# A change to a kernel

A Trainium2 kernel in Tile. Each change is traced through the code before it is run; then its result is given, and at the end why.

## The inputs

From the reference program:

~~~python
D_MODEL = 1024
BATCH = 1
SEQ = 256
DEPTH = 2
GRID_W = 64
CTX_LEN = 256
HEAD_DIM = 64
A_HEADS = 8
A_KV_HEADS = 2
B_HEADS = 8
NB_KH_MAX = 8
NB_KW = 16
C_HEADS = 16
C_KV_HEADS = 2
C_WINDOW = 128
Q_BLOCK = 128
D_FF = 2816
CONV_W = 3
ROPE_THETA = 10000.0
LN_EPS = 1e-5
RMS_EPS = 1e-6
NEG = -1e30
DN_ALPHA = (2 * DEPTH) ** 0.25
DN_BETA = (8 * DEPTH) ** -0.25
N_EVEN = (DEPTH + 1) // 2
N_ODD = DEPTH // 2
A_Q = A_HEADS * HEAD_DIM
A_KV = A_KV_HEADS * HEAD_DIM
B_W = B_HEADS * HEAD_DIM
EVEN_IN = A_Q + 2 * A_KV + 3 * B_W
EVEN_MIX = A_Q + B_W
C_Q = C_HEADS * HEAD_DIM
C_KV = C_KV_HEADS * HEAD_DIM
ODD_IN = C_Q + 2 * C_KV
ODD_MIX = C_Q
CHUNK = 64
EPS = 1e-6
MLA_HEADS = 6
MLA_Q_RANK = 256
MLA_KV_RANK = 128
MLA_NOPE = 64
MLA_ROPE = 32
MLA_V = 64
DIFF_HEADS = 6
DIFF_QK = 32
DIFF_V = 2 * DIFF_QK
CH_HEADS = 4
CH_HD = 64
CH_LEFT = 8
CH_BAND = (CH_LEFT + 1) * CHUNK
REL_MAX = 256
N_REL = REL_MAX + CHUNK
MLA_WIDTH = MLA_HEADS * MLA_V
DIFF_WIDTH = DIFF_HEADS * DIFF_V
def setup_inputs(seed=0):
    out = dict(first_inputs(seed))
    for name, value in second_inputs(seed + 1).items():
        if name != "x":
            out[name + "_2"] = value
    return out
def setup_inputs(seed=0):
    import zlib
    import numpy as np
    out = dict(_drawn_inputs(seed))
    spreads = {}
    factors = {'ev_q_gain': 8.0,
     'ev_k_gain': 8.0,
     'ev_rpb': 8.0,
     'od_sink': 8.0,
     'ffn_conv_b': 6.391,
     'attn_norm_2': 4.201,
     'mla_q_norm_2': 8.0,
     'mla_kv_norm_2': 6.359,
     'diff_norm_2': 32.078,
     'mla_out_norm_2': 23.999,
     'chunk_out_norm_2': 26.579,
     'ffn_norm_2': 7.429,
     'ffn_conv_b_2': 6.984,
     'final_norm_2': 26.992}
    for name, (base, spread) in spreads.items():
        noise = np.random.default_rng([zlib.crc32(name.encode()), seed]).standard_normal(out[name].shape)
        drawn = base * np.exp(spread * noise) if base else spread * noise
        out[name] = __import__('jax').numpy.asarray(drawn.astype(out[name].dtype))
    for name, factor in factors.items():
        out[name] = (out[name] * factor).astype(out[name].dtype)
    return out
~~~

## The kernel

This version passes the check below. Parts that the changes do not touch are left out, as marked.

~~~python
import math
from contextlib import ExitStack
import numpy as np
import concourse.bass as bass
import concourse.tile as tile
from concourse import mybir
from concourse._compat import with_exitstack
F32 = mybir.dt.float32
F32R = mybir.dt.float32r
I32 = mybir.dt.int32
AF = mybir.ActivationFunctionType
ALU = mybir.AluOpType
AX = mybir.AxisListType
P = 128
DM = 1024
KC = 8
DFF = 2816
NFF = 22
ALPHA = 4.0 ** 0.25
NEGM = -1e30
def host_constants():
    t = np.arange(256)
    row, col = (t // 64).astype(np.float32), (t % 64).astype(np.float32)
    half = 32
    inv = (np.float32(10000.0) ** (-np.arange(0, half, 2, dtype=np.float32) / np.float32(half))).astype(np.float32)
    ar, ac = row[:, None] * inv, col[:, None] * inv
    ang = np.concatenate([ar, ar, ac, ac], -1).astype(np.float32)
# ... lines 28 to 46 left out
    once[:, 0:256] = np.tile(mb[::-1], (2, 4))
# ... lines 48 to 53 left out
def kernel_body(ctx: ExitStack, tc: tile.TileContext, I, out, dbg=None):
    nc = tc.nc
    dbg = dbg or {}
    const = ctx.enter_context(tc.tile_pool(name="const", bufs=1))
    stream = ctx.enter_context(tc.tile_pool(name="stream", bufs=1))
    stat = ctx.enter_context(tc.tile_pool(name="stat", bufs=1))
    ring = ctx.enter_context(tc.tile_pool(name="ring", bufs=1))
    psum = ctx.enter_context(tc.tile_pool(name="psum", bufs=1, space=bass.MemoryType.PSUM))
    uid = [0]
    def nm(s):
        uid[0] += 1
        return f"{s}{uid[0]}"
    nwork = {}
    work_pool = [None, None]
    def work_phase(**bufs):
        if work_pool[0] is not None:
            work_pool[0].close()
        nwork.clear()
        nwork.update(bufs)
        work_pool[0] = ExitStack()
        work_pool[1] = work_pool[0].enter_context(tc.tile_pool(name=nm("work"), bufs=1, reuse_waits="tile"))
    def wtile(tag, shape, dt):
        return work_pool[1].tile([P] + list(shape), dt, tag=tag, bufs=nwork[tag], name=nm(tag))
    ctx.callback(lambda: work_pool[0] and work_pool[0].close())
    def bt(shape, dt=F32):
        return wtile("b", shape, dt)
    def mt(shape, dt=F32):
        return wtile("m", shape, dt)
    def sm(shape, dt=F32):
        return wtile("s", shape, dt)
    def at(shape, dt=F32R):
        return stream.tile([P] + list(shape), dt, tag="a", bufs=8, name=nm("a"))
    def xt():
        return stream.tile([P, DM], F32, tag="x", bufs=4, name=nm("x"))
    def st(n):
        return stat.tile([P, n], F32, tag="st", bufs=36, name=nm("st"))
    BANKS = dict(acc=4, t=3, o=1)
    def pt(tag="t"):
        tag = "acc" if tag == "s" else tag
        return psum.tile([P, 512], F32, tag=tag, bufs=BANKS[tag], name=nm("ps_" + tag))
    first = ExitStack()
    const1 = first.enter_context(tc.tile_pool(name="const1", bufs=1))
    work_phase(b=5, kb=4, vb=2, pd=2, bb=2, bh=2, xr=2, s=7)
    def ct(shape, dt=F32, name="c", pool=None):
        return (pool or const).tile([P] + list(shape), dt, name=name, tag=name)
    def c1(shape, dt=F32, name="c"):
        return ct(shape, dt, name, const1)
    DVE, ACT, POOL = mybir.EngineType.DVE, mybir.EngineType.Activation, mybir.EngineType.Pool
    def ordered(*engines):
        return tc.manual_schedule(engines=set(engines))
    turn = [0]
    def ev(o, i, act=1, dve=1):
        turn[0] += 1
        if turn[0] % (act + dve) < act:
            nc.scalar.copy(o, i)
        else:
            nc.vector.tensor_copy(o, i)
    def TT(o, a, b, op, e=None):
        (e or nc.vector).tensor_tensor(o, a, b, op=op)
    def STT(o, a, s, b, op0, op1):
        nc.vector.scalar_tensor_tensor(o, a, s, b, op0=op0, op1=op1)
    def f(x):
        return x.bitcast(F32)
    nload, last_load = [0], [None]
    RING = dict(r=3, h=4, l=4)
    def araw(shape):
        return ring.tile([P] + shape, F32, tag="wa", bufs=2, name=nm("wa"))
    def wload(src, r0, nr, c0, w):
        nload[0] += 1
        def new(c, dt):
            if nload[0] % 5 == 0 and "uh" in nwork:
                return wtile("u" + c, [nr, w], dt)
            return ring.tile([P, nr, w], dt, tag="w" + c, bufs=RING[c], name=nm("w" + c))
        raw, hi, lo = new("r", F32), new("h", F32R), new("l", F32R)
        last_load[0] = nc.sync.dma_start(raw, src[r0:r0 + P * nr, c0:c0 + w].rearrange("(k p) f -> p k f", p=P))
        nc.scalar.copy(hi, raw)
        TT(lo, raw, f(hi), ALU.subtract, nc.gpsimd if nload[0] % 4 == 0 else None)
        return hi, lo
    class ActT:
        def __init__(self, nkc, T):
            self.T, self.npk = T, 512 // T
            self.tiles = [at([self.npk, 2, T]) for _ in range((nkc + self.npk - 1) // self.npk)]
        def hi(self, kc, sl=slice(None)):
            return self.tiles[kc // self.npk][:, kc % self.npk, 0, sl]
        def lo(self, kc, sl=slice(None)):
            return self.tiles[kc // self.npk][:, kc % self.npk, 1, sl]
    def tok(t):
        return slice(t * P, (t + 1) * P)
    def prod_tok(act, nkc, src, c0, w, toks, use):
        per = max(1, min(nkc, 1024 // w))
        while nkc % per:
            per -= 1
        toks = list(toks)
        steps = list(range(0, nkc, per))
        wts = {}
        for t0 in range(0, len(toks), 2):
            ps = {t: pt("acc") for t in toks[t0:t0 + 2]}
            for k0 in steps:
                if t0 == 0:
                    wts[k0] = wload(src, k0 * P, per, c0, w)
                if k0 in steps[:-2]:
                    prod_part(act, nkc, ps, k0, per, *wts[k0], w)
            for t in ps:
                for k0 in steps[-2:]:
                    prod_part(act, nkc, {t: ps[t]}, k0, per, *wts[k0], w)
                use(t, ps[t])
    def prod_part(act, nkc, ps, k0, per, hi, lo, w):
            for t in ps:
                for k in range(per):
                    kc = k0 + k
                    ah, al = act.hi(kc, tok(t)), act.lo(kc, tok(t))
                    nc.tensor.matmul(ps[t][:, :w], ah, hi[:, k, :], start=(kc == 0), stop=False)
                    nc.tensor.matmul(ps[t][:, :w], ah, lo[:, k, :], start=False, stop=False)
                    nc.tensor.matmul(ps[t][:, :w], al, hi[:, k, :], start=False, stop=(kc == nkc - 1))
    keep = ct([288], F32, "keep")
    nc.sync.dma_start(keep, I["k_keep"])
    ident = keep[:, 0:128]
    perm128 = keep[:, 128:256]
    invf = keep[:, 256:272]
    nhalf = keep[:, 272:273]
    kfirst = c1([416], F32, "kfirst")
    nc.sync.dma_start(kfirst, I["k_first"])
    cosT = kfirst[:, 0:128].rearrange("p (b d) -> p b d", b=2)
    sinT = kfirst[:, 128:256].rearrange("p (b d) -> p b d", b=2)
    perm64 = kfirst[:, 256:384]
    selcol = kfirst[:, 384:416]
    def rsqrt(o, v):
        n = v.shape[-1]
        nc.gpsimd.tensor_tensor(o, v, nhalf if n == 1 else nhalf.to_broadcast([P, n]), op=ALU.pow)
    def tr(o, i, n=P):
        nc.tensor.transpose(o, i, ident[:n, :n])
    xin = []
    crows = sm([128])
    nc.sync.dma_start(crows[0:8, :], I["c"].rearrange("o (k p) -> (o k) p", p=P))
    nc.sync.dma_start(crows[8:16, :], I["c_ctx"].rearrange("(k p) -> k p", p=P))
    for t in range(4):
        x = xt()
        src = I["x"] if t < 2 else I["ctx"]
        nc.sync.dma_start(x, src[0, (t % 2) * P:(t % 2 + 1) * P, :])
        xin.append(x)
    cTw = c1([KC, 64], F32, "cTw")
    nc.gpsimd.memset(cTw, 0.0)
    ps = pt()
    tr(ps[:, 0:16], crows[0:16, :], 16)
# ... lines 198 to 203 left out
    def cols(dst, rows, n):
        r = sm([128])
        o = 0
        for a in rows:
            k = a.shape[0]
            nc.sync.dma_start(r[o:o + k, :], a)
            o += k
        assert o == n, (o, n)
        p_ = pt()
        tr(p_[:, 0:n], r[0:n, :], n)
        nc.vector.tensor_copy(dst, p_[:, 0:n])
    def r128(a, pat):
        return a.rearrange(pat, p=P)
    adab = c1([96], F32, "adab")
    cols(adab, [r128(I["ada_b"], "l (k p) -> (l k) p")], 96)
    lncol = c1([64], F32, "lncol")
    cols(lncol, [r128(I["ln_g"], "l s (k p) -> (l s k) p"), r128(I["ln_b"], "l s (k p) -> (l s k) p")], 64)
    lngc = lncol[:, 0:32].rearrange("p (a k) -> p a k", k=8)
    lnbc = lncol[:, 32:64].rearrange("p (a k) -> p a k", k=8)
    gates = c1([DM], F32, "gates")
    nc.gpsimd.memset(gates, 0.0)
    for l in range(2):
        for gi, kind in enumerate((2, 5)):
            r = 2 * (2 * l + gi)
            nc.sync.dma_start(
                gates[r:r + 2, :], I["ada_b"][l:l + 1, kind * DM:(kind + 1) * DM].to_broadcast([2, DM]))
    mcol = c1([2, 4, 8, 2], F32, "mcol")
    KIND = {0: 0, 1: 1, 3: 2, 4: 3}
    def ada_chunk(l, n, bank="acc"):
        kind, quarter = n // 4, n % 4
        gi = 2 * l + (0 if kind == 2 else 1) if kind in (2, 5) else 0
        sh = 32 - 2 * gi
        raws = []
        for q in range(2):
            raw = araw([4, 256])
            nc.sync.dma_start(raw, I["ada_w"][l, q * 512:q * 512 + 512, n * 256:n * 256 + 256]
                              .rearrange("(k p) f -> p k f", p=P))
            raws.append(raw)
        p_ = pt(bank)
        for q in range(2):
            for j in range(4):
                nc.tensor.matmul(p_[32 * j:32 * j + 32, 0:256], cTw[:, 4 * q + j, sh:sh + 32], raws[q][:, j, :],
                                 start=(q == 0), stop=(q == 1))
        if kind in (2, 5):
            g = gates[:, quarter * 256:quarter * 256 + 256]
            TT(g, p_[:, 0:256], g, ALU.add)
            return
        a = sm([256])
        nc.scalar.copy(a, p_[:, 0:256])
        p2 = pt()
        for i in range(2):
            tr(p2[:, i * P:(i + 1) * P], a[:, i * P:(i + 1) * P])
        red = st(4)
        nc.vector.tensor_reduce(
            red.rearrange("p (f c) -> p f c", c=2),
            p2[:, 0:256].rearrange("p (f j c) -> p f c j", f=2, j=4)[:, :, 0:2, :], axis=AX.X, op=ALU.add)
        b0 = 48 * l + kind * 8 + quarter * 2
        STT(mcol[:, l, KIND[kind], quarter * 2:quarter * 2 + 2, :], red.rearrange("p (f c) -> p f c", c=2),
            1.0 if kind in (1, 4) else 0.0,
            adab[:, b0:b0 + 2].unsqueeze(2).to_broadcast([P, 2, 2]), ALU.add, ALU.add)
    def bcast_gate(l, gi, who, tag="b"):
        r = 2 * (2 * l + gi) + who
        sel = sm([P])
        nc.vector.tensor_copy(sel, selcol[:, r:r + 1].to_broadcast([P, P]))
        g = wtile(tag, [DM], F32)
        for half in range(2):
            p_ = pt()
            nc.tensor.matmul(p_, sel, gates[:, half * 512:half * 512 + 512], start=True, stop=True)
            ev(g[:, half * 512:half * 512 + 512], p_)
        return g
    GB = c1([3, 2, 8, 2], F32, "GB")
    def make_gb(idx, lnrow, l, ks, kb):
        g_, b_ = lngc[:, lnrow, :], lnbc[:, lnrow, :]
        gb = g_.unsqueeze(2).to_broadcast([P, 8, 2])
        bb = b_.unsqueeze(2).to_broadcast([P, 8, 2])
        s1, sh = mcol[:, l, ks], mcol[:, l, kb]
        TT(GB[:, idx, 0], s1, gb, ALU.mult)
        TT(GB[:, idx, 1], s1, bb, ALU.mult)
        TT(GB[:, idx, 1], GB[:, idx, 1], sh, ALU.add)
    def actT_piece(dst, pairs, affine, t0, k2):
        sl = slice(t0, t0 + 256)
        p_ = pt()
        pv = p_.rearrange("p (k t) -> p k t", k=2)
        for kk in range(2):
            for i, x in enumerate(pairs):
                kc = 2 * k2 + kk
                tr(pv[:, kk, i * P:(i + 1) * P], x[:, kc * P:(kc + 1) * P])
        if affine(0)[1] is None:
            for kk in range(2):
                kc = 2 * k2 + kk
                m, _ = affine(kc)
                nc.scalar.mul(dst.hi(kc, sl), pv[:, kk], m)
                STT(dst.lo(kc, sl), pv[:, kk], m, f(dst.hi(kc, sl)), ALU.mult, ALU.subtract)
            return lambda: None
        tf = sm([2, 256])
        m, a = affine(2 * k2)
        nc.scalar.activation(tf[:, 0], pv[:, 0], AF.Identity, bias=a, scale=m)
        m, a = affine(2 * k2 + 1)
        nc.vector.tensor_scalar(tf[:, 1], pv[:, 1], m, a, op0=ALU.mult, op1=ALU.add)
        def split():
            if dst.npk == 2:
                nc.scalar.copy(dst.tiles[k2][:, :, 0, :], tf)
                TT(dst.tiles[k2][:, :, 1, :], tf, f(dst.tiles[k2][:, :, 0, :]), ALU.subtract)
            else:
                for kk in range(2):
                    kc = 2 * k2 + kk
                    nc.scalar.copy(dst.hi(kc, sl), tf[:, kk])
                    TT(dst.lo(kc, sl), tf[:, kk], f(dst.hi(kc, sl)), ALU.subtract)
        return split
    def to_actT(dst, pairs, affine, t0=0):
        split = None
        with ordered(DVE, ACT):
            for k2 in range(4):
                nxt = actT_piece(dst, pairs, affine, t0, k2)
                if split:
                    split()
                split = nxt
            split()
    xT = ActT(8, 512)
    W = I["ev_w_in"][0]
    acc0 = {t: pt("acc") for t in (2, 3, 0, 1)}
    for quarter in range(4):
        for kind in range(2):
            ada_chunk(0, 4 * kind + quarter, "o")
        for w in range(2):
            actT_piece(xT, xin[2 * w:2 * w + 2],
                       lambda kc: (mcol[:, 0, 1, kc, w:w + 1], mcol[:, 0, 0, kc, w:w + 1]), 256 * w, quarter)()
        hi, lo = wload(W, quarter * 256, 2, 0, 384)
        prod_part(xT, 8, acc0, 2 * quarter, 2, hi, lo, 384)
    fillers = [(0, n) for n in range(8, 24)] + [(1, n) for n in range(24)]
    def filler(n=1, bank="acc"):
        for _ in range(n):
            if fillers:
                ada_chunk(*fillers.pop(0), bank)
    maskB = c1([256], F32, "maskB")
    nc.sync.dma_start(maskB, I["k_once"][:, 0:256])
    maskW = c1([2, 256], F32R, "maskW")
    cm = ct([384], F32R, "cm")
    for dst, o, w in ((maskW.rearrange("p b k -> p (b k)"), 256, 512), (cm, 768, 384)):
        r_ = sm([w])
        nc.sync.dma_start(r_, I["k_once"][:, o:o + w])
        nc.scalar.copy(dst, r_)
    ident_r = ct([P], F32R, "ident_r")
# ... lines 347 to 349 left out
    def stack_split(stage, src, nh, scale, hi_first):
        o = 0 if hi_first else 64
        hi, lo = stage[:, :, o:o + 64], stage[:, :, 64 - o:128 - o]
        nc.scalar.mul(hi, src, scale)
        STT(lo, src, scale, f(hi), ALU.mult, ALU.subtract)
    def k_split(nh, src, scale):
        d, lo = sm([nh, 128], F32R), sm([nh * 64], F32R)
        nc.scalar.mul(d.rearrange("p h (a d) -> p h a d", a=2), src.unsqueeze(2).to_broadcast([P, nh, 2, 64]), scale)
        STT(lo.rearrange("p (h d) -> p h d", d=64), src, scale, f(d[:, :, 0:64]), ALU.mult, ALU.subtract)
        return d, lo
    def k_transposed(src, nh, kk_dst, klo_dst, scale=1.0):
        d, lo = k_split(nh, src, scale)
        p_ = pt()
        for i in range(nh):
            tr(p_[:, i * P:(i + 1) * P], f(d[:, i, :]))
        pv = p_.rearrange("p (h q) -> p h q", q=P)
        for dst, a, b in kk_dst:
            ev(dst, pv[:, a:b, :])
        p_ = pt()
        for i in range(nh // 2):
            tr(p_[:, i * P:(i + 1) * P], f(lo[:, i * P:(i + 1) * P]))
        ev(klo_dst, p_[:, 0:nh // 2 * P].rearrange("p (h q) -> p h q", q=P))
    def transposes(pd, nk, heads_n):
        nkb = nk // P
        res = []
        per = 4 // nkb
        for h0 in range(0, heads_n, per):
# ... lines 377 to 383 left out
            d = sm([512])
            ev(d[:, 0:w], p_[:, 0:w])
            for i, h in enumerate(hs):
                res.append(d[:, i * nkb * P:(i + 1) * nkb * P].rearrange("p (k q) -> p k q", k=nkb))
        return res
    def pv_pair(ops, col, pts, vs):
        nkb = pts[0].shape[1]
        for kb in range(nkb):
            for s in range(2):
                nc.tensor.matmul(ops[64 * s:64 * s + 64, col:col + P], vs(s, kb), pts[s][:, kb, :],
                                 start=(kb == 0), stop=(kb == nkb - 1))
    def o_to_tok(ops, npair, rs, dst):
        w = npair * P
        u = sm([512])
        ev(u[:, :w], ops[:, :w])
        p_ = pt()
        for i in range(npair):
            tr(p_[:, i * P:(i + 1) * P], u[:, i * P:(i + 1) * P])
        TT(dst.rearrange("p (h d) -> p h d", d=64), p_[:, :w].rearrange("p (h d) -> p h d", d=64),
           rs.unsqueeze(2).to_broadcast([P, 2 * npair, 64]), ALU.mult)
    class HeadsT:
        def __init__(self, nt, halves):
            self.tiles = {(t, hf): new() for t in range(nt) for hf, new in enumerate(halves)}
        def half(self, t, hf):
            return self.tiles[t, hf].rearrange("p (k a t) -> p k a t", k=4, a=2)
        def hi(self, kc, sl):
            return self.half(sl.start // P, kc // 4)[:, kc % 4, 0, :]
        def lo(self, kc, sl):
            return self.half(sl.start // P, kc // 4)[:, kc % 4, 1, :]
    def o_norm(ops, npair, rs, dst):
        w = npair * P
        r = sm([w])
        nc.vector.tensor_copy(r.rearrange("p (h d) -> p h d", d=64), rs.unsqueeze(2).to_broadcast([P, 2 * npair, 64]))
        p_ = pt()
        for i in range(npair):
            tr(p_[:, i * P:(i + 1) * P], r[:, i * P:(i + 1) * P])
        u, v = sm([w]), sm([npair, P])
        nc.scalar.copy(u, p_[:, :w])
        TT(v, ops[:, :w].rearrange("p (k t) -> p k t", t=P), u.rearrange("p (k t) -> p k t", t=P), ALU.mult)
        nc.scalar.copy(dst[:, :, 0, :], v)
        TT(dst[:, :, 1, :], v, f(dst[:, :, 0, :]), ALU.subtract)
    gain = c1([2, 64], F32, "gain")
    nc.sync.dma_start(gain[:, 0, :], I["ev_q_gain"].to_broadcast([P, 64]))
    nc.sync.dma_start(gain[:, 1, :], I["ev_k_gain"].to_broadcast([P, 64]))
    def rope(dst, src, nh, t, alloc):
        c = cosT[:, t, :].unsqueeze(1).to_broadcast([P, nh, 64])
        tmp = alloc([nh, 64])
        sv = src.rearrange("p h (a b i) -> p h a b i", a=2, b=2)
        tv = tmp.rearrange("p h (a b i) -> p h a b i", a=2, b=2)
        sn = sinT[:, t, :].rearrange("p (a b i) -> p a b i", a=2, b=2)
        for b in range(2):
            TT(tv[:, :, :, b, :], sv[:, :, :, 1 - b, :],
               sn[:, :, b, :].unsqueeze(1).to_broadcast([P, nh, 2, 16]), ALU.mult, nc.gpsimd if b else nc.vector)
        TT(dst, src, c, ALU.mult)
        TT(dst, dst, tmp, ALU.add)
# ... lines 439 to 442 left out
    def norm_rope(t, h0, nh, p_):
        e1 = sm([nh, 64])
        ev(e1, p_[:, 0:nh * 64].rearrange("p (h d) -> p h d", d=64))
        sq = sm([nh, 64])
        nc.scalar.square(sq, e1)
        ss = st(nh)
        nc.vector.tensor_reduce(ss, sq, axis=AX.X, op=ALU.add)
        v_ = st(nh)
        nc.vector.tensor_scalar(v_, ss, 1.0 / 64, 1e-6, op0=ALU.mult, op1=ALU.add)
        rs = st(nh)
        rsqrt(rs, v_)
        for k, a, b in ((0, 0, min(nh, 8 - h0)), (1, 8 - h0, nh)):
            if a < b:
                nc.gpsimd.tensor_tensor(e1[:, a:b], e1[:, a:b], gain[:, k:k + 1].to_broadcast([P, b - a, 64]), op=ALU.mult)
        TT(e1, e1, rs.unsqueeze(2).to_broadcast([P, nh, 64]), ALU.mult)
        if t < 2:
            qn = sm([nh, 64])
# ... lines 460 to 462 left out
    def q_stage(t, qn, heads_):
        n = len(heads_)
        sq_ = wtile("pd", [n, 128], F32R)
        for i0, i1, first in ((0, sum(h < 4 for h, _ in heads_), True), (sum(h < 4 for h, _ in heads_), n, False)):
            if i0 == i1:
                continue
# ... lines 469 to 472 left out
            a = heads_[i0][0] % 4
            ev(qA[t // 2, 0 if first else 1][:, a:a + i1 - i0, tok(t % 2)],
               p_[:, 0:(i1 - i0) * P].rearrange("p (h q) -> p h q", q=P))
    def use_a0(t, p_):
        qn = norm_rope(t, 0, 6, p_)
        q_stage(t, qn, [(h, h) for h in range(6)])
    def use_a1(t, p_):
        ev(vA[:, t, :], p_[:, 256:384])
        qn = norm_rope(t, 6, 4, p_)
        q_stage(t, qn, [(6, 0), (7, 1)])
        k_transposed(qn[:, 2:4], 2, [(kkA[:, :, tok(t)], 0, 2)], kloA[:, tok(t)].unsqueeze(1))
    for t, p_ in acc0.items():
        use_a0(t, p_)
    filler()
    prod_tok(xT, 8, W, 384, 384, (2, 3, 0, 1), use_a1)
    filler()
    yT = HeadsT(4, [lambda: stream.tile([P, DM], F32R, tag="x", bufs=4, name=nm("y")), lambda: at([DM])])
    def attn_l0(qb, pairs, score, v_of, dst):
# ... lines 491 to 495 left out
        for i0 in range(0, n, per):
# ... lines 497 to 500 left out
            banks = [pt("s"), pt("s")]
            view = lambda i: banks[i % 2][:, (i // 2) * nk:(i // 2) * nk + nk]
            for i, h in enumerate(hs_):
                score(h, view(i), slice(k0, k0 + nk))
            for i in range(2):
                nc.vector.tensor_reduce(nmx[:, i * per:(i + 1) * per], banks[i].rearrange("p (h k) -> p h k", h=per),
                                        axis=AX.X, op=ALU.max, negate=True)
            for i in range(nh):
                j = (i % 2) * per + i // 2
# ... lines 510 to 512 left out
            for ip in range(per):
                pv_pair(ops, (i0 + ip) * P, pts[2 * ip:2 * ip + 2],
                        lambda s, kb: v_of(hs_[2 * ip + s], k0 // P + kb))
        rs = st(2 * n)
        nc.vector.reciprocal(rs, rsum)
        o_norm(ops, n, rs, dst)
    def project_b(g):
        qk = []
        for kind in range(2):
            wts = [wload(W, k * 512, 4, 768 + 512 * kind + 256 * g, 256) for k in range(2)]
            for pr in range(2):
# ... lines 524 to 531 left out
                nc.scalar.mul(d[:, 0, :], p_, sc)
                STT(d[:, 1, :], p_, sc, f(d[:, 0, :]), ALU.mult, ALU.subtract)
                qk.append(d)
        v = wtile("vb", [4, 256], F32)
        prod_tok(xT, 8, W, 1792 + 256 * g, 256, (2, 3, 0, 1), lambda t, p_: ev(v[:, t, :], p_[:, 0:256]))
        return qk[0:2], qk[2:4], v
    def load_bias(g, qb, pr):
        bb = wtile("bb", [2, 256], F32)
        for ql in range(2):
            for h in range(2):
                base = I["ev_rpb"][0, 4 * g + 2 * pr + h]
                src = bass.AP(base.tensor, base.offset + (7 - 2 * qb - ql) * 31 - 48, [[1, 64], [31, 4], [1, 64]])
                with tc.issue_after(last_load[0].ins):
                    nc.sync.dma_start(bb[64 * ql:64 * ql + 64, h, :].rearrange("p (a b) -> p a b", a=4), src)
        nc.gpsimd.tensor_tensor(bb, bb, maskB.unsqueeze(1).to_broadcast([P, 2, 256]), op=ALU.add)
        d = wtile("bh", [2, 2, 256], F32R)
        nc.scalar.copy(d[:, 0], bb)
        nc.gpsimd.tensor_tensor(d[:, 1], bb, f(d[:, 0]), op=ALU.subtract)
        return d
    def attend_a(qb):
        def score(h, o, ks):
            q, hs, k = qA[qb // 2, h // 4][:, h % 4, tok(qb % 2)], 64 * (h // 4), h // 4
            nc.tensor.matmul(o, q, kkA[:, k, ks], start=True, stop=False)
            nc.tensor.matmul(o, q[hs:hs + 64], kloA[hs:hs + 64, ks], start=False, stop=True)
        attn_l0(qb, [(0, 1), (2, 3), (4, 5), (6, 7)], score,
                lambda h, kb: vA[:, kb, (h // 4) * 64:(h // 4) * 64 + 64], yT.half(qb, 0))
    def attend_b(qb, g, qs, ks_, v):
        bias = {pr: load_bias(g, qb, pr) for pr in range(2)} if qb < 2 else None
        def score(h, o, ks):
            pr, hs = h // 2, 64 * (h % 2)
            q, k = qs[pr][hs:hs + 64, :, tok(qb)], ks_[pr][hs:hs + 64, :, ks]
            nc.tensor.matmul(o, q[:, 0, :], k[:, 0, :], start=True, stop=False)
            nc.tensor.matmul(o, q[:, 0, :], k[:, 1, :], start=False, stop=False)
            nc.tensor.matmul(o, q[:, 1, :], k[:, 0, :], start=False, stop=bias is None)
            if bias:
                nc.tensor.matmul(o[:, 0:256], perm64_r, bias[pr][:, 0, h % 2, :], start=False, stop=False)
                nc.tensor.matmul(o[:, 0:256], perm64_r, bias[pr][:, 1, h % 2, :], start=False, stop=True)
        attn_l0(qb, [(0, 1), (2, 3)], score, lambda h, kb: v[:, kb, h * 64:h * 64 + 64],
                yT.half(qb, 1)[:, 2 * g:2 * g + 2])
    b0 = project_b(0)
    filler(2)
# ... lines 573 to 583 left out
    def bcrow(a):
        g = bt([DM])
        nc.sync.dma_start(g, a.to_broadcast([P, DM]))
        return g
    def ln_token(halves, xres, gate):
        tt = bt([DM])
        stats = stat.tile([P, 2, 6], F32, tag="bn", bufs=4, name=nm("bn"))
        for hh in range(2):
# ... lines 592 to 605 left out
    def ln_res(xh, lg, lb, e=None, o=None):
        r = xt() if o is None else o
        e = e or nc.gpsimd
        e.tensor_tensor(r, xh, lg, op=ALU.mult)
        e.tensor_tensor(r, r, lb, op=ALU.add)
        return r
# ... lines 612 to 614 left out
        wr = r128(I[cw][l], "j (k p) -> (j k) p")
        cols(taps[:, li, 0:128], [wr[0:128, :]], 128)
        cols(taps[:, li, 128:176], [wr[128:132, :], r128(I[cb][l:l + 1], "o (k p) -> (o k) p")], 48)
    def ffn_up(li, T, act, wup, s, causal):
# ... lines 619 to 652 left out
        for a, g in zip(accs["a"], accs["g"]):
# ... lines 654 to 658 left out
            nc.scalar.copy(h[:, 0], th)
            TT(h[:, 1], th, f(h[:, 0]), ALU.subtract)
            for k in range(npk):
                res.append(lambda part, t, h=h, k=k: h[:, part, k * T + t * P:k * T + (t + 1) * P])
        return res
    def ffn(li, T, act, wup, wdn, causal, before_last=None, last=None):
        if T == 256:
# ... lines 666 to 690 left out
            return acc
        parts = [(0, 6), (6, 12), (12, 18), (18, 22)]
        hs = {}
        ysb = [bt([DM]) for _ in range(4)]
        def down_part(ip):
            f0, f1 = parts[ip]
            for hf in range(2):
                sl = slice(hf * 512, hf * 512 + 512)
# ... lines 699 to 707 left out
                for t in range(4):
                    if ip == 0:
                        ev(ysb[t][:, sl], acc[t])
                    else:
                        TT(ysb[t][:, sl], acc[t], ysb[t][:, sl], ALU.add)
        def down_last(use):
            f0, f1 = parts[-1]
            wts = {(hf, f2): wload(wdn, f2 * P, 2, hf * 512, 512) for hf in range(2) for f2 in range(f0, f1, 2)}
            for pair in ((2, 3), (0, 1)):
                acc = {(t, hf): pt("acc") for t in pair for hf in range(2)}
                for (t, hf), o in acc.items():
                    for ff in range(f0, f1):
                        hi, lo = wts[hf, f0 + (ff - f0) // 2 * 2]
                        k, h = (ff - f0) % 2, hs[ff]
                        nc.tensor.matmul(o, h(0, t), hi[:, k, :], start=(ff == f0), stop=False)
                        nc.tensor.matmul(o, h(0, t), lo[:, k, :], start=False, stop=False)
                        nc.tensor.matmul(o, h(1, t), hi[:, k, :], start=False, stop=(ff == f1 - 1))
                use(pair, acc)
        for ip, (f0, f1) in enumerate(parts):
            for s in range(f0 // 2, f1 // 2):
                hs[2 * s], hs[2 * s + 1] = ffn_up(li, T, act, wup, s, causal)
                if 0 < s < 9:
                    filler(1, "t")
            if ip == len(parts) - 1:
                down_last(lambda pair, acc: last(ysb, pair, acc))
                break
            down_part(ip)
            for f0_ in range(f0, f1):
                hs.pop(f0_)
            if ip == len(parts) - 2:
                make_gb(1, 1, 1, 1, 0)
                before_last(ysb)
    g2 = [bcast_gate(0, 0, w, "kb") for w in range(2)]
    def x_half(t, hf):
        x = wtile("xr", [512], F32)
        src = I["x"] if t < 2 else I["ctx"]
        nc.sync.dma_start(x, src[0, (t % 2) * P:(t % 2 + 1) * P, hf * 512:hf * 512 + 512])
        return x
    Wo = I["ev_w_out"][0]
    tts = [xt() for _ in range(4)]
    bns = [stat.tile([P, 2, 6], F32, tag="bn", bufs=4, name=nm("bn")) for _ in range(4)]
    def ln_half(tt, bn, src, hf, gate, x):
        sl = slice(hf * 512, hf * 512 + 512)
        TT(tt[:, sl], src, gate[:, sl], ALU.mult)
        STT(tt[:, sl], x, ALPHA, tt[:, sl], ALU.mult, ALU.add)
        nc.vector.bn_stats(bn[:, hf, :], tt[:, sl])
    def ln_finish(tt, bn):
        mv = st(2)
        nc.vector.bn_aggr(mv, bn)
        ve = st(1)
        nc.vector.tensor_scalar(ve, mv[:, 1:2], 1e-5, None, op0=ALU.add)
        rs = st(1)
        rsqrt(rs, ve)
        nmr = st(1)
        STT(nmr, mv[:, 0:1], -1.0, rs, ALU.mult, ALU.mult)
        nc.scalar.activation(tt[:, 0:512], tt[:, 0:512], AF.Identity, bias=nmr, scale=rs)
        nc.vector.tensor_scalar(tt[:, 512:1024], tt[:, 512:1024], rs, nmr, op0=ALU.mult, op1=ALU.add)
    xT = ActT(8, 512)
    x1 = {}
    for w in (1, 0):
        pair = (2 * w, 2 * w + 1)
        for hf in range(2):
            prod_tok(yT, 8, Wo, hf * 512, 512, pair,
                     lambda t, p_: ln_half(tts[t], bns[t], p_, hf, g2[t // 2], x_half(t, hf)))
        with ordered(DVE):
            for t in pair:
                ln_finish(tts[t], bns[t])
        to_actT(xT, [tts[t] for t in pair],
                lambda kc: (GB[:, 0, 0, kc, w:w + 1], GB[:, 0, 1, kc, w:w + 1]), t0=256 * w)
    work_phase(ur=1, uh=1, ul=1, b=14, s=8)
    lg, lb = bcrow(I["ln_g"][0, 0:1, :]), bcrow(I["ln_b"][0, 0:1, :])
    for t in (2, 3, 0, 1):
        x1[t] = ln_res(tts[t], lg, lb, o=tts[t])
    if "x1" in dbg:
        for t in range(4):
            nc.sync.dma_start(dbg["x1"][t], x1[t])
    g5 = [bcast_gate(0, 1, w) for w in range(2)]
    x2in = xT
    xT = ActT(8, 512)
    x2 = []
    bns = [stat.tile([P, 2, 6], F32, tag="bn", bufs=4, name=nm("bn")) for _ in range(4)]
    def residual(ysb):
        for t in (2, 3, 0, 1):
            nc.gpsimd.tensor_tensor(ysb[t], ysb[t], g5[t // 2], op=ALU.mult)
            STT(ysb[t], x1[t], ALPHA, ysb[t], ALU.mult, ALU.add)
    def norm_pair(ysb, pair, acc):
        w = pair[0] // 2
        if w == 0:
            lg, lb = bcrow(I["ln_g"][0, 1:2, :]), bcrow(I["ln_b"][0, 1:2, :])
        with ordered(DVE, POOL):
            for t in pair:
                for hf in range(2):
                    sl = slice(hf * 512, hf * 512 + 512)
                    tmp = sm([512])
                    TT(tmp, acc[t, hf], g5[w][:, sl], ALU.mult)
                    TT(ysb[t][:, sl], ysb[t][:, sl], tmp, ALU.add)
                    nc.vector.bn_stats(bns[t][:, hf, :], ysb[t][:, sl])
                ln_finish(ysb[t], bns[t])
            if w == 0:
                x2.extend(ln_res(ysb[t], lg, lb) for t in pair)
        to_actT(xT, [ysb[t] for t in pair],
                lambda kc: (GB[:, 1, 0, kc, w:w + 1], GB[:, 1, 1, kc, w:w + 1]), t0=256 * w)
    ffn(0, 512, x2in, I["ffn_w_up"][0], I["ffn_w_down"][0], False, residual, norm_pair)
    if "x2" in dbg:
        for t in range(2):
            nc.sync.dma_start(dbg["x2"][t], x2[t])
    work_phase(ur=1, uh=1, ul=1, b=11, s=8)
    late = ctx.enter_context(tc.tile_pool(name="late", bufs=1, side="right"))
    def cl(shape, dt=F32, name="c"):
        return ct(shape, dt, name, late)
    W = I["od_w_in"][0]
    vv = sm([4, 128])
    kk1 = bt([2, 512], F32R)
    klo1 = sm([512], F32R)
    def use_kv(t, p_):
        e1 = sm([2, 64])
        nc.scalar.copy(e1, p_[:, 0:128].rearrange("p (h d) -> p h d", d=64))
        ev(vv[:, t, :], p_[:, 128:256])
        if t < 2:
            r = sm([2, 64])
            rope(r, e1, 2, t, sm)
            e1 = r
        k_transposed(e1, 2, [(kk1[:, :, tok(t)], 0, 2)], klo1[:, tok(t)].unsqueeze(1))
    prod_tok(xT, 8, W, 1024, 256, (2, 3, 0, 1), use_kv)
    sinkb = c1([16], F32, "sinkb")
    nc.sync.dma_start(sinkb, I["od_sink"].to_broadcast([P, 16]))
    yT = HeadsT(2, [lambda: at([DM])] * 2)
    qg = []
    def project_q(g):
        qs = [bt([4, 256], F32R) for _ in range(2)]
        qg.append(qs)
        def use(t, p_):
            e1 = sm([8, 64])
            nc.scalar.copy(e1, p_.rearrange("p (h d) -> p h d", d=64))
            r = sm([8, 64])
            rope(r, e1, 8, t, sm)
            sq_ = bt([8, 128], F32R)
            stack_split(sq_, r, 8, 0.125, g == 0)
            for h0 in (0, 4):
                p2 = pt()
                for i in range(4):
                    tr(p2[:, i * P:(i + 1) * P], f(sq_[:, h0 + i, :]))
                ev(qs[h0 // 4][:, :, tok(t)], p2.rearrange("p (h q) -> p h q", h=4))
        prod_tok(xT, 8, W, g * 512, 512, range(2), use)
    project_q(0)
    project_q(1)
    for g in range(2):
        qs = qg[g]
        hs = 64 * g
        for qb in range(2):
            ops = pt("o")
            rsum = st(8)
            for ip in range(4):
# ... lines 861 to 863 left out
                for s in range(2):
                    h = 2 * ip + s
                    q = qs[h // 4][:, h % 4, tok(qb)]
                    nc.tensor.matmul(views[s], q, kk1[:, g, :], start=True, stop=False)
                    nc.tensor.matmul(views[s], q[hs:hs + 64], klo1[hs:hs + 64, :], start=False, stop=False)
                    nc.tensor.matmul(views[s][:, 0:256], ident_r, maskW[:, qb, :], start=False, stop=True)
                    nc.vector.tensor_reduce(mx[:, s:s + 1], views[s], axis=AX.X, op=ALU.max)
                sk = sinkb[:, g * 8 + 2 * ip:g * 8 + 2 * ip + 2]
                TT(mx, mx, sk, ALU.max)
# ... lines 873 to 880 left out
                pts = transposes(pd, 512, 2)
                pv_pair(ops, ip * P, pts, lambda s, kb: vv[:, kb, g * 64:g * 64 + 64])
                filler(1 if len(fillers) > 4 else 0)
            rs = st(8)
            nc.vector.reciprocal(rs, rsum)
            o_norm(ops, 4, rs, yT.half(qb, g))
    g2 = bcast_gate(1, 0, 0)
    make_gb(2, 2, 1, 3, 2)
    tts = [bt([DM]) for _ in range(2)]
    bns = [stat.tile([P, 2, 6], F32, tag="bn", bufs=4, name=nm("bn")) for _ in range(2)]
    for hf in range(2):
        prod_tok(yT, 8, I["od_w_out"][0], hf * 512, 512, range(2),
                 lambda t, p_: ln_half(tts[t], bns[t], p_, hf, g2, x2[t][:, hf * 512:hf * 512 + 512]))
    lg, lb = bcrow(I["ln_g"][1, 0:1, :]), bcrow(I["ln_b"][1, 0:1, :])
    xT = ActT(8, 256)
    x1 = []
    with ordered(DVE, POOL):
        for t in range(2):
            ln_finish(tts[t], bns[t])
        x1.extend(ln_res(tts[t], lg, lb) for t in range(2))
    to_actT(xT, tts, lambda kc: (GB[:, 2, 0, kc, 0:1], GB[:, 2, 1, kc, 0:1]))
    b2 = cl([54], F32, "b2")
    R = lambda n, pat: r128(I[n], pat)
# ... lines 904 to 907 left out
    posi = sm([256], I32)
    nc.sync.dma_start(posi, I["positions_2"].to_broadcast([P, 256]))
    posf = sm([256])
    nc.vector.tensor_copy(posf, posi)
    pci = late.tile([P, 2], I32, tag="pci", name="pci")
    nc.sync.dma_start(pci, I["positions_2"].rearrange("o (b p) -> p (o b)", p=P), allow_slow_non_contiguous=True)
    pcf = st(2)
    nc.vector.tensor_copy(pcf, pci)
# ... lines 916 to 920 left out
    MAGIC = 12582912.0
    nc.vector.tensor_scalar(kq, ang, float(np.float32(1.0 / (2 * math.pi))), MAGIC, op0=ALU.mult, op1=ALU.add)
    nc.vector.tensor_scalar(kq, kq, MAGIC, None, op0=ALU.subtract)
    c1 = 6.28125
    c2 = float(np.float32(2 * math.pi - c1).view(np.uint32) & np.uint32(0xFFFFF000)) if False else 0.0019350051879882812
# ... lines 926 to 937 left out
    dist = sm([384])
    nc.vector.tensor_scalar(dist[:, 0:128], posf[:, 0:128], pcf[:, 0:1], None, op0=ALU.subtract)
    nc.vector.tensor_scalar(dist[:, 128:384], posf, pcf[:, 1:2], None, op0=ALU.subtract)
    STT(dist, dist, -1.0, dist, ALU.mult, ALU.max)
    dbias_t = late.tile([P, 6, 384], F32, name="dbias", tag="dbias")
# ... lines 943 to 946 left out
    lam4 = sm([2, 4, 32])
    nc.sync.dma_start(lam4, I["diff_lambda_2"].rearrange("l a d -> (l a d)").unsqueeze(0).to_broadcast([P, 256])
                        .rearrange("p (l a d) -> p l a d", l=2, a=4))
    lp = sm([2, 2, 32])
    l2 = lam4.rearrange("p l (a b) d -> p l a b d", b=2)
    TT(lp, l2[:, :, :, 0, :], l2[:, :, :, 1, :], ALU.mult)
    ls = st(4)
    nc.vector.tensor_reduce(ls.rearrange("p (l a) -> p l a", l=2), lp, axis=AX.X, op=ALU.add)
    le = st(4)
    nc.scalar.activation(le, ls, AF.Exp)
    nlam = cl([2], F32, "nlam")
    LI = [0.8 - 0.6 * math.exp(-0.3 * l) for l in range(2)]
    for l in range(2):
        STT(nlam[:, l:l + 1], le[:, 2 * l + 1:2 * l + 2], -LI[l], le[:, 2 * l:2 * l + 1], ALU.add, ALU.subtract)
    GB2 = cl([2, 8], F32, "GB2")
    TT(GB2[:, 0], lngc[:, 3, :], b2[:, 0:8], ALU.mult)
    TT(GB2[:, 1], lnbc[:, 3, :], b2[:, 0:8], ALU.mult)
    acc = ffn(1, 256, xT, I["ffn_w_up"][1], I["ffn_w_down"][1], False)
# ... lines 965 to 967 left out
    with ordered(DVE, POOL):
        for t in range(2):
            tt = bt([DM])
            bn = stat.tile([P, 2, 6], F32, tag="bn", bufs=4, name=nm("bn"))
            for hf in range(2):
                ln_half(tt, bn, acc[t, hf], hf, g5, x1[t][:, hf * 512:hf * 512 + 512])
            ln_finish(tt, bn)
            xhat.append(tt)
        x.append(ln_res(xhat[0], lg, lb))
    xT = ActT(8, 256)
    to_actT(xT, xhat, lambda kc: (GB2[:, 0, kc:kc + 1], GB2[:, 1, kc:kc + 1]))
    x.append(ln_res(xhat[1], lg, lb, nc.vector))
    if "x3" in dbg:
        for t in range(2):
            nc.sync.dma_start(dbg["x3"][t], x[t])
    work_pool[0].close()
    work_pool[0] = None
    first.close()
    work_phase(ur=1, uh=1, ul=1, b=12, m=5, s=6)
    def rms_stat(src_list, width):
        n = len(src_list)
        ss = st(n)
        for i, s in enumerate(src_list):
            junk = bt([width])
            nc.scalar.activation(junk, s, AF.Square, accum_out=ss[:, i:i + 1])
        v_ = st(n)
        nc.vector.tensor_scalar(v_, ss, 1.0 / width, 1e-6, op0=ALU.mult, op1=ALU.add)
        rs = st(n)
        rsqrt(rs, v_)
        return rs
    def rms_tok(x_):
        rs = rms_stat([x_], DM)
        o = bt([DM])
        nc.vector.tensor_scalar(o, x_, rs, None, op0=ALU.mult)
        return o
    SM = 96.0 ** -0.5
    SD = 32.0 ** -0.5
    for l in range(2):
        W = I["w_in_2"][l]
        if l:
            xT = ActT(8, 256)
            to_actT(xT, x, lambda kc: (b2[:, l * 8 + kc:l * 8 + kc + 1], None))
        rx, rxd, rx8 = [], [], []
        for t in range(2):
            rx.append(rms_stat([x[t]], DM))
            rxd.append(st(1))
            nc.vector.tensor_scalar(rxd[t], rx[t], SD, None, op0=ALU.mult)
# ... lines 1015 to 1017 left out
        for h in range(4):
            base = I["chunk_rel_bias_2"][l, h]
            for b in range(2):
                w = 256 if b == 0 else 128
                src = bass.AP(base.tensor, base.offset + (1 if b == 0 else 129), [[1, 128], [1, w]])
                nc.sync.dma_start(cb[b][:, h, :], src)
        cT = ActT(3, 256)
        krope = sm([2, 32])
        cqn = []
        def use_m(t, p_):
# ... lines 1028 to 1046 left out
            cqn.append(c_)
        prod_tok(xT, 8, W, 0, 416, range(2), use_m)
        for k in range(3):
            p_ = pt()
# ... lines 1051 to 1055 left out
            nc.scalar.copy(cT.hi(k), tf)
            TT(cT.lo(k), tf, f(cT.hi(k)), ALU.subtract)
        cqT = cT
        class Shift:
            T, npk = 256, 2
            def hi(self, kc, sl=slice(None)):
                return cqT.hi(2, sl)
            def lo(self, kc, sl=slice(None)):
                return cqT.lo(2, sl)
        qf = [mt([6, 96]) for _ in range(2)]
        kf = [mt([6, 96]) for _ in range(2)]
        vm = mt([2, 384])
        for half in range(2):
            prod_tok(cT, 2, I["mla_w_uq_2"][l], half * 288, 288, range(2),
                     lambda t, p_: nc.scalar.activation(
                         qf[t][:, 3 * half:3 * half + 3, :],
                         p_[:, 0:288].rearrange("p (h d) -> p h d", d=96), AF.Copy, scale=SM))
        for half in range(2):
            def use_kv2(t, p_):
                pv_ = p_[:, 0:384].rearrange("p (h d) -> p h d", d=128)
                nc.scalar.copy(kf[t][:, 3 * half:3 * half + 3, 0:64], pv_[:, :, 0:64])
                nc.vector.tensor_copy(vm[:, t, 192 * half:192 * half + 192].rearrange("p (h d) -> p h d", d=64),
                                      pv_[:, :, 64:128])
# ... lines 1079 to 1124 left out
        def use_c(t, pq):
            sq_ = sm([4, 128], F32R)
            sv = sq_.rearrange("p (a b) x -> p a b x", b=2)
            s4 = pq[:, 0:256].rearrange("p (a b d) -> p a b d", b=2, d=64)
            stack_split(sv[:, :, 0], s4[:, :, 0], 2, rx8[t], True)
            stack_split(sv[:, :, 1], s4[:, :, 1], 2, rx8[t], False)
            p_ = pt()
            for i in range(4):
                tr(p_[:, i * P:(i + 1) * P], f(sq_[:, i, :]))
            ev(qc[:, :, tok(t)], p_.rearrange("p (h q) -> p h q", h=4))
            k_transposed(pq[:, 256:512].rearrange("p (h d) -> p h d", d=64), 4,
                         [(kc_[:, :, tok(t)], 0, 4)], klc[:, :, tok(t)], rx[t])
        vc = sm([2, 256])
        def project_c():
            prod_tok(xT, 8, W, 1568, 512, range(2), use_c)
            prod_tok(xT, 8, W, 2080, 256, range(2), lambda t, p_: nc.scalar.mul(vc[:, t, :], p_[:, 0:256], rx[t]))
        ytok = [xt() for _ in range(2)]
        def attend_mc(qb, kind, npair, per):
# ... lines 1143 to 1146 left out
                for i0 in range(0, npair, per):
# ... lines 1148 to 1152 left out
                    for i in range(nh):
# ... lines 1154 to 1157 left out
                        if kind == "m":
                            qo, ko = s * 256 + qb * P, slice(s * 256, s * 256 + 256)
                            Q, K = qm[i0], km[i0]
# ... lines 1161 to 1251 left out
        yT = ActT(8, 256)
        def ygain(kc):
            if kc < 3:
                c = 38 + l * 3 + kc
            elif kc < 6:
                c = 44 + l * 3 + kc - 3
            else:
                c = 50 + l * 2 + kc - 6
            return b2[:, c:c + 1], None
        to_actT(yT, ytok, ygain)
        xa = [xt() for _ in range(2)]
        for hf in range(2):
# ... lines 1264 to 1269 left out
        acc = ffn(2 + l, 256, xT, I["w_ffn_in_2"][l], I["w_ffn_out_2"][l], True)
# ... lines 1271 to 1284 left out
_INS = [
# ... lines 1286 to 1291 left out
def host_arrays(inputs):
    arrays = {n: np.ascontiguousarray(inputs[n]) for n in _INS}
    rb = arrays["chunk_rel_bias_2"][:, :, ::-1]
    arrays["chunk_rel_bias_2"] = np.ascontiguousarray(np.pad(rb, ((0, 0), (0, 0), (0, 64))))
    arrays["k_keep"], arrays["k_first"], arrays["k_once"] = host_constants()
    return arrays
def build(nc, arrays, dbg=None):
    I = {n: nc.dram_tensor(f"in_{n}", a.shape, mybir.dt.from_np(a.dtype), kind="ExternalInput").ap()
         for n, a in arrays.items()}
    out = nc.dram_tensor("out_0", (1, 256, 1024), F32, kind="ExternalOutput").ap()
    D = {n: nc.dram_tensor("dbg_" + n, s, F32, kind="ExternalOutput").ap() for n, s in (dbg or {}).items()}
    with tile.TileContext(nc, schedule_with_timeline_sim=True) as tc:
        kernel_body(tc, I, out, D)
def kernel(**inputs):
    import concourse.bacc as bacc
    from concourse.bass_utils import run_bass_kernel_spmd
    arrays = host_arrays(inputs)
    nc = bacc.Bacc("TRN2", target_bir_lowering=False, num_devices=1)
    build(nc, arrays)
    r = run_bass_kernel_spmd(nc, [{f"in_{n}": a for n, a in arrays.items()}], core_ids=[0])
    return r.results[0]["out_0"]
~~~

## The check

Each version is built for the chip and then run in the instruction-level simulator with its race detector on. The run must end, and the outputs must be finite and agree with the reference within bounds. A version can fail by a data race, a semaphore race, a deadlock, NaN or inf, wrong values, a read of memory that it has not written, or a refusal by the build. The simulator fills memory that was never written with NaN and refuses most reads of bytes that still belong to an earlier tile. Tile gives a tile its slot at its first write; tiles of one tag take their slots in the order in which the code first writes them, while other ready work may be reordered; a deadlock over slots is found when the kernel is built.

## Change 1, to the kernel above

~~~diff
--- before.py
+++ after.py
@@ -114,7 +114,7 @@
         nc.vector.scalar_tensor_tensor(o, a, s, b, op0=op0, op1=op1)
     def f(x):
         return x.bitcast(F32)
-    nload, last_load = [0], [None]
+    nload, last_load, share = [0], [None], [4]
     RING = dict(r=3, h=4, l=4)
     def araw(shape):
         return ring.tile([P] + shape, F32, tag="wa", bufs=2, name=nm("wa"))
@@ -127,7 +127,7 @@
         raw, hi, lo = new("r", F32), new("h", F32R), new("l", F32R)
         last_load[0] = nc.sync.dma_start(raw, src[r0:r0 + P * nr, c0:c0 + w].rearrange("(k p) f -> p k f", p=P))
         nc.scalar.copy(hi, raw)
-        TT(lo, raw, f(hi), ALU.subtract, nc.gpsimd if nload[0] % 4 == 0 else None)
+        TT(lo, raw, f(hi), ALU.subtract, nc.gpsimd if nload[0] % share[0] == 0 else None)
         return hi, lo
     class ActT:
         def __init__(self, nkc, T):
@@ -263,13 +263,8 @@
             adab[:, b0:b0 + 2].unsqueeze(2).to_broadcast([P, 2, 2]), ALU.add, ALU.add)
     def bcast_gate(l, gi, who, tag="b"):
         r = 2 * (2 * l + gi) + who
-        sel = sm([P])
-        nc.vector.tensor_copy(sel, selcol[:, r:r + 1].to_broadcast([P, P]))
         g = wtile(tag, [DM], F32)
-        for half in range(2):
-            p_ = pt()
-            nc.tensor.matmul(p_, sel, gates[:, half * 512:half * 512 + 512], start=True, stop=True)
-            ev(g[:, half * 512:half * 512 + 512], p_)
+        nc.sync.dma_start(g, gates[r:r + 1, :].to_broadcast([P, DM]))
         return g
     GB = c1([3, 2, 8, 2], F32, "GB")
     def make_gb(idx, lnrow, l, ks, kb):
@@ -764,16 +759,18 @@
         nc.vector.tensor_scalar(tt[:, 512:1024], tt[:, 512:1024], rs, nmr, op0=ALU.mult, op1=ALU.add)
     xT = ActT(8, 512)
     x1 = {}
+    share[0] = 2
+    for hf in range(2):
+        prod_tok(yT, 8, Wo, hf * 512, 512, (2, 3, 0, 1),
+                 lambda t, p_: ln_half(tts[t], bns[t], p_, hf, g2[t // 2], x_half(t, hf)))
     for w in (1, 0):
         pair = (2 * w, 2 * w + 1)
-        for hf in range(2):
-            prod_tok(yT, 8, Wo, hf * 512, 512, pair,
-                     lambda t, p_: ln_half(tts[t], bns[t], p_, hf, g2[t // 2], x_half(t, hf)))
         with ordered(DVE):
             for t in pair:
                 ln_finish(tts[t], bns[t])
         to_actT(xT, [tts[t] for t in pair],
                 lambda kc: (GB[:, 0, 0, kc, w:w + 1], GB[:, 0, 1, kc, w:w + 1]), t0=256 * w)
+    share[0] = 4
     work_phase(ur=1, uh=1, ul=1, b=14, s=8)
     lg, lb = bcrow(I["ln_g"][0, 0:1, :]), bcrow(I["ln_b"][0, 0:1, :])
     for t in (2, 3, 0, 1):
~~~

### Trace

1. The diff, hunk by hunk.
- `nload, last_load, share = [0], [None], [4]` adds a one-element Python list.
- In `wload`, the divisor that picks the engine of the `lo` subtraction becomes `share[0]`. It touches ring tags wr, wh and wl.
- `bcast_gate` loses its `sel` tile (tag s), two matmuls into tag t banks and two evacuations. It gains one SP DMA from `gates[r:r+1, :]`, an SBUF row, to `g` of [128, 1024].
- In the `Wo` product, `share[0]` goes to 2 and the half loop moves outside the pair loop. All four tokens run for hf=0, then all four for hf=1; `ln_finish` and `to_actT` follow. Among the tags touched: acc, x, xr, bn, wr, wh, wl, a. `share[0]` then returns to 4.

2. `share`. It is bound before `wload` is defined and read as `share[0]`. Value 4 reproduces the old selection; value 2 sends every second subtraction to `nc.gpsimd`. The operands `lo`, `raw` and `f(hi)` are ring tiles in SBUF, so the rule that GpSimd cannot touch PSUM is not met. The engine already executes this subtraction at every fourth load, and Tile orders it from the tile accesses. Closed by `return ring.tile([P, nr, w], dt, tag="w" + c, ...)`.

3. Weights in the new product. With w=512, `per = max(1, min(8, 1024 // 512))` = 2, so steps are 0, 2, 4, 6. One call makes four `wload`s and keeps them in `wts` for both pairs. `"uh"` is not in this work phase, so all come from the ring: 4 hi tiles in h=4, 4 lo tiles in l=4, raw cycling through 3. Can the loads block? Raw is freed after the copy and subtraction. The four hi/lo tiles stay until the (0,1) matmuls of that half, and hf=1 then takes their slots. The weights alone form no cycle.

4. The gate DMA, as data. What does row r hold? In `ada_chunk`, `p_[32 * j:32 * j + 32, 0:256]` receives chunks `cTw[:, 4 * q + j, ...]` for q=0,1. For j=0 that is contraction chunks 0 and 4, for j=1 chunks 1 and 5, for j=3 chunks 3 and 7. Partitions 32j+r therefore hold four partial sums, and `TT(g, p_[:, 0:256], g, ALU.add)` adds all 128 partitions into `gates`. The bias is placed only at `gates[r:r + 2, :]`, in group j=0.

The other path confirms the layout: `tensor_reduce` over `"p (f j c) -> p f c j"` sums j explicitly. The removed matmul contracted all 128 partitions with `selcol`. The definition of `selcol` is in the omitted part of `host_constants`, but the printed partial sums show that a full gate needs four rows. The new DMA copies row r only: the bias plus chunks 0 and 4 of 8. For l=0, gi=0, who=0 that is row 0 without rows 32, 64 and 96. The gates come out finite and wrong.

5. The gate DMA, as an operand. It is SBUF to SBUF on SP, with the same dtype and no transpose. The source repeats one partition 128 times. The Trainium skill's DMA page allows a source to repeat (a broadcast) and takes the partition from dim 0, which is where the repeat stands. It does not say specifically that a zero partition step on SBUF is accepted. A refusal is possible but has no printed support. The destination names every element once, and the read follows writes to `gates` that Tile tracks.

6. Slots of tag x in the moved loop. `xt()` uses `tag="x", bufs=4`. Before this point, `yT = HeadsT(4, [lambda: stream.tile(... tag="x", bufs=4 ...), lambda: at([DM])])` placed four `y` tiles, (0,0), (1,0), (2,0) and (3,0), in the same four slots. `tts = [xt() for _ in range(4)]` reserves nothing until first write, which is `TT(tt[:, sl], src, gate[:, sl], ALU.mult)` in `ln_half`. So `tts[2]` needs a `y` tile to be finished with. When does that happen? `HeadsT.hi` and `lo` read `half(t, 0)` for kc 0..3, in every product of token t: once for hf=0 and once for hf=1.

7. The old order by hand. For w=1, hf=0 takes acc banks 1 and 2 for tokens 2 and 3; hf=1 takes banks 3 and 4 for the same tokens. All four products fit in `BANKS = dict(acc=4, t=3, o=1)` with no evacuation. PE can finish reading y(2,0) and y(3,0), two x slots come free, `tts[2]` and `tts[3]` are written, and the banks drain. The pair (0,1) repeats this. That is the reason the pair loop stood outside.

8. The new order by hand. The hf=0 call: t0=0 takes banks 1 and 2 for tokens 2 and 3. Its `use` calls `ln_half(tts[2], ...)`, whose first write needs an x slot. y(2,0) still has hf=1 matmuls ahead, as have the other three `y` tiles. The write waits, and banks 1 and 2 stay held because that `TT` is their reader. t0=2 takes banks 3 and 4 for tokens 0 and 1, whose uses wait in turn behind the first write of `tts[2]`, tiles of one tag being first written in code order. The hf=1 call then needs a fifth acc bank for its first matmul of token 2.

Can anything break this? Bank 1 is released after `ln_half` of token 2 at hf=0. That needs an x slot, an x slot needs some y(t,0) finished, and this needs its hf=1 matmuls, which need an acc bank. Reordering does not help: no hf=1 matmul can start without a bank, and none of the four banks drains without an x slot.

9. Could a spare slot exist? The original `xin` tiles share tag x and do not add to its four slots. `x_half` uses tag xr with two slots. The printed code between `yT` and the product takes no other x tile, and the omitted lines there cannot remove the printed hf=1 reads of `yT`. The tags t and o are separate from acc. The cycle stands for every schedule.

10. Remaining places. `ln_finish` and `to_actT` come after both halves, and four `bns` tiles fit bufs=4. Dropping `sel` only lowers pressure on tag s.

11. Weighing. Two faults follow from printed lines: a slot cycle between tag x and tag acc, and gates missing three of four partial sums. The cycle is found while the build schedules, before any value exists, so it comes first. A refusal of the broadcast source is only a possibility. The forecast is a deadlock at build, with wrong values behind it.

Verdict before the run: it deadlocks (chance of passing: 2 in 100).

### Result

The version deadlocked.

~~~text
DeadlockException: Deadlock detected!
Tile xr697_3097 (needed by I-3098, InstDMACopy from kernel.py::739) is waiting for a slot of tag 'xr' of pool 'work1' (bufs=2); all of that tag's slots are held by xr693_3037, xr694_3054.
Tile wa850_4218 (needed by I-4219, InstDMACopy from kernel.py::239) is waiting for a slot of tag 'wa' of pool 'ring' (bufs=2); all of that tag's slots are held by wa820_3947, wa821_3949.
Tile x665_2961 (needed by I-3039, InstTensorTensor from kernel.py::112) is waiting for a slot of tag 'x' of pool 'stream' (bufs=4); all of that tag's slots are held by y217_953, y219_955, y221_957, y223_959.
Tile ps_acc699_3119 (needed by I-3127, InstMatmult from kernel.py::165) is waiting for a slot of tag 'acc' of pool 'psum' (bufs=4); all of that tag's slots are held by ps_acc679_2975, ps_acc680_2976, ps_acc695_3059, ps_acc696_3060.
Tile wh773_3448 (needed by I-3451, InstTensorCopy from kernel.py::129) is waiting for a slot of tag 'wh' of pool 'ring' (bufs=4); all of that tag's slots are held by wh702_3122, wh705_3140, wh708_3158, wh711_3164.
Tile wr796_3697 (needed by I-3700, InstDMACopy from kernel.py::128) is waiting for a slot of tag 'wr' of pool 'ring' (bufs=3); all of that tag's slots are held by wr772_3447, wr782_3565, wr785_3571.
If the tiles on a line above must be live at the same time, raise bufs= for their tag or give some of them another tag.
  line 1307, in kernel: build(nc, arrays)
  line 1300, in build: with tile.TileContext(nc, schedule_with_timeline_sim=True) as tc:
~~~

## Trying a fix

Steps 6 and 8 found this cycle: x665_2961 waits for slots held by y217 to y223, and ps_acc699_3119 for four undrained banks. A repair can drain hf=0 without an x slot. Step 4's lost gate sum, from the new DMA in `bcast_gate`, also needs mending.

~~~diff
--- before.py
+++ after.py
@@ -264,6 +264,11 @@
     def bcast_gate(l, gi, who, tag="b"):
         r = 2 * (2 * l + gi) + who
+        sel = sm([P])
+        nc.vector.tensor_copy(sel, selcol[:, r:r + 1].to_broadcast([P, P]))
         g = wtile(tag, [DM], F32)
-        nc.sync.dma_start(g, gates[r:r + 1, :].to_broadcast([P, DM]))
+        for half in range(2):
+            p_ = pt()
+            nc.tensor.matmul(p_, sel, gates[:, half * 512:half * 512 + 512], start=True, stop=True)
+            ev(g[:, half * 512:half * 512 + 512], p_)
         return g
     GB = c1([3, 2, 8, 2], F32, "GB")
@@ -761,7 +766,13 @@
     x1 = {}
     share[0] = 2
-    for hf in range(2):
-        prod_tok(yT, 8, Wo, hf * 512, 512, (2, 3, 0, 1),
-                 lambda t, p_: ln_half(tts[t], bns[t], p_, hf, g2[t // 2], x_half(t, hf)))
+    part0 = {}
+    def keep_half(t, p_):
+        part0[t] = sm([512])
+        ev(part0[t], p_)
+    def both_halves(t, p_):
+        for hf, src in enumerate((part0[t], p_)):
+            ln_half(tts[t], bns[t], src, hf, g2[t // 2], x_half(t, hf))
+    for hf, use in enumerate((keep_half, both_halves)):
+        prod_tok(yT, 8, Wo, hf * 512, 512, (2, 3, 0, 1), use)
     for w in (1, 0):
         pair = (2 * w, 2 * w + 1)
~~~

The hf=0 banks drain into four of the seven s slots, so the hf=1 products of tokens 2 and 3 can run, finish y(2,0) and y(3,0) and free x slots for `tts`. No tag grows, since `sm([512])` already exists; `to_actT` holds at most two more s tiles. The restored matmul sums all gate rows again. The four-token weight reuse and `share` stay. The remaining risk is a left-out line with a long-lived s tile, which seems small. Chance of passing: 88 in 100.

The patched version passed the check.

The run confirms that the patched version builds and gives right values in the simulator; it was not run on a chip. The patch cures the slot cycle and keeps `share` and the four-token weight reuse. It gives up the gate DMA and adds an evacuation per token. That "The restored matmul sums all gate rows again" rests on left-out `selcol` lines, so it is likely. No run tested that hunk alone.

## Why change 1 failed

The deciding rule is Tile's: a tile takes its slot at first write and keeps it until its accessors finish. The check's text gives the first half; the message shows the second.

Before the change, the pair loop stood outside. Two tokens times two halves filled the four banks without an evacuation, so the last reads of two y tiles never waited for an x slot.

On a chip. The build stops while the instructions are being ordered, so no program exists and nothing reaches a chip.

The trace in hindsight. The forecast of the deadlock was right. Step 8 decided it, and step 9's doubt about a spare slot is settled by the message.

Step 5's doubt, whether the `to_broadcast` DMA from an SBUF row is accepted, stays open: the patched version has no such DMA. Step 4's second fault, one row copied where four partial sums are needed, was never run by itself, because the build stopped first. Step 4 left `selcol` unseen but rested on printed lines. The patched version takes the matmul path again.

To carry over. When a loop is reordered so that more accumulators finish before a shared operand's last read, check whether their evacuation first-writes a tile whose tag's slots that operand still holds, and count the banks left for the remaining reads.
